# A change to a kernel

A Trainium2 kernel in Tile. Each change is traced through the code before it is run; then its result is given, and at the end why.

## The reference

~~~python
import math
import jax, jax.numpy as jnp
from jax import lax
import numpy as np
D_MODEL = 2048
BATCH = 1
SEQ = 256
DEPTH = 1
D_RNN = 2048
RNN_BLOCKS = 16
RNN_BLOCK_W = D_RNN // RNN_BLOCKS
CONV_W = 4
LRU_C = 8.0
HEAD_DIM = 128
HEADS_PER_GROUP = 8
DILATED_GROUPS = ((128, 1), (512, 4), (2048, 16))
N_GROUPS = len(DILATED_GROUPS)
N_ATTN_HEADS = N_GROUPS * HEADS_PER_GROUP
D_QKV = N_ATTN_HEADS * HEAD_DIM
D_ATTN_OUT = HEADS_PER_GROUP * HEAD_DIM
ATTN_BLOCK = 128
ROPE_THETA = 500000.0
ROT_DIM = HEAD_DIM // 4
NORM_EPS = 1e-6
SPLIT_SIZES = (D_RNN, D_RNN, D_QKV, D_QKV, D_QKV, D_ATTN_OUT, D_MODEL, D_MODEL)
D_IN_TOTAL = 2 * D_RNN + 3 * D_QKV + D_ATTN_OUT + 2 * D_MODEL
kernel_name = "hybrid_rglru_dilated_attn_block"
def rms_norm(x, g):
    xf = x.astype(jnp.float32)
    y = xf * lax.rsqrt(jnp.mean(xf * xf, axis=-1, keepdims=True) + NORM_EPS)
    return (y * g.astype(jnp.float32)).astype(x.dtype)
def split_columns(p):
    offs, acc = [], 0
    for s in SPLIT_SIZES[:-1]:
        acc += s
        offs.append(acc)
    return jnp.split(p, offs, axis=-1)
def partial_rope(t, pos):
    half = ROT_DIM // 2
    inv = jnp.exp(-math.log(ROPE_THETA) * jnp.arange(half, dtype=jnp.float32) * (2.0 / ROT_DIM))
    ang = pos.astype(jnp.float32)[:, None] * inv[None, :]
    cos = jnp.cos(ang)[None, :, None, :]
    sin = jnp.sin(ang)[None, :, None, :]
    tr = t[..., :ROT_DIM].astype(jnp.float32)
    t1, t2 = tr[..., :half], tr[..., half:]
    rot = jnp.concatenate([t1 * cos - t2 * sin, t2 * cos + t1 * sin], axis=-1)
    return jnp.concatenate([rot.astype(t.dtype), t[..., ROT_DIM:]], axis=-1)
def rg_lru(u, conv_w, conv_b, w_rg, b_rg, w_ig, b_ig, lru_lambda):
    B, S, C = u.shape
    xc = lax.conv_general_dilated(
        u, conv_w[:, None, :].astype(u.dtype), window_strides=(1,), padding=[(CONV_W - 1, 0)],
        dimension_numbers=("NWC", "WIO", "NWC"), feature_group_count=C) + conv_b
    xb = xc.reshape(B, S, RNN_BLOCKS, RNN_BLOCK_W)
    r = jax.nn.sigmoid(jnp.einsum('bsnc,ncd->bsnd', xb, w_rg).reshape(B, S, C) + b_rg)
    i = jax.nn.sigmoid(jnp.einsum('bsnc,ncd->bsnd', xb, w_ig).reshape(B, S, C) + b_ig)
    log_a = -LRU_C * r.astype(jnp.float32) * jax.nn.softplus(-lru_lambda.astype(jnp.float32))
    a = jnp.exp(log_a)
    b = jnp.sqrt(-jnp.expm1(2.0 * log_a)) * (i * xc).astype(jnp.float32)
    def combine(left, right):
        a1, b1 = left
        a2, b2 = right
        return a1 * a2, a2 * b1 + b2
    _, h = lax.associative_scan(combine, (a, b), axis=1)
    return h.astype(u.dtype)
def dilated_group_attention(q, k, v, window, dilation):
    B, S, H, D = q.shape
    L = S // dilation
    steps = window // dilation
    n_blk = -(-L // ATTN_BLOCK)
    Lp = n_blk * ATTN_BLOCK
    def to_blocks(t):
        t = t.reshape(B, L, dilation, H, D).transpose(0, 2, 1, 3, 4)
        t = jnp.pad(t, ((0, 0), (0, 0), (0, Lp - L), (0, 0), (0, 0)))
        return t.reshape(B, dilation, n_blk, ATTN_BLOCK, H, D)
    def with_prev(t):
        prev = jnp.pad(t, ((0, 0), (0, 0), (1, 0), (0, 0), (0, 0), (0, 0)))[:, :, :-1]
        return jnp.concatenate([prev, t], axis=3)
    qb = to_blocks(q).astype(jnp.float32)
    kk = with_prev(to_blocks(k)).astype(jnp.float32)
    vv = with_prev(to_blocks(v)).astype(jnp.float32)
    s = jnp.einsum('brnqhd,brnkhd->brnhqk', qb, kk) * (D ** -0.5)
    qi = jnp.arange(ATTN_BLOCK)[:, None]
    kj = jnp.arange(2 * ATTN_BLOCK)[None, :]
    dist = qi + ATTN_BLOCK - kj
    key_pos = jnp.arange(n_blk)[:, None, None] * ATTN_BLOCK + kj[None] - ATTN_BLOCK
    valid = (dist >= 0)[None] & (dist <= steps)[None] & (key_pos >= 0)
    s = jnp.where(valid[None, None, :, None], s, -1e30)
    m = jnp.max(s, axis=-1)
    p = jnp.exp(s - m[..., None])
    l = jnp.sum(p, axis=-1)
    o = jnp.einsum('brnhqk,brnkhd->brnqhd', p, vv) / jnp.swapaxes(l, -1, -2)[..., None]
    log_den = jnp.swapaxes(m + jnp.log(l), -1, -2)
    def from_blocks(t):
        rest = t.shape[4:]
        t = t.reshape((B, dilation, Lp) + rest)[:, :, :L]
        t = jnp.moveaxis(t, 1, 2)
        return t.reshape((B, S) + rest)
    return from_blocks(o), from_blocks(log_den)
def setup_inputs(seed: int = 0) -> dict:
    key = jax.random.key(seed)
    ks = jax.random.split(key, 16)
    f32 = jnp.float32
    nrm = lambda k, shape, scale: jax.random.normal(k, shape, f32) * scale
    u = jax.random.uniform(ks[8], (DEPTH, D_RNN), f32, 0.9, 0.999)
    s = u ** (1.0 / LRU_C)
    lru_lambda = jnp.log(s) - jnp.log1p(-s)
    return {
        "x": jax.random.normal(ks[0], (BATCH, SEQ, D_MODEL), f32),
        "ln_pre_g": 1.0 + nrm(ks[1], (DEPTH, D_MODEL), 0.02),
        "w_in": nrm(ks[2], (DEPTH, D_MODEL, D_IN_TOTAL), D_MODEL ** -0.5),
        "conv_w": nrm(ks[3], (DEPTH, CONV_W, D_RNN), CONV_W ** -0.5),
        "conv_b": nrm(ks[4], (DEPTH, D_RNN), 0.02),
        "w_rg": nrm(ks[5], (DEPTH, RNN_BLOCKS, RNN_BLOCK_W, RNN_BLOCK_W), RNN_BLOCK_W ** -0.5),
        "b_rg": nrm(ks[6], (DEPTH, D_RNN), 0.02),
        "w_ig": nrm(ks[7], (DEPTH, RNN_BLOCKS, RNN_BLOCK_W, RNN_BLOCK_W), RNN_BLOCK_W ** -0.5),
        "b_ig": nrm(ks[9], (DEPTH, D_RNN), 0.02),
        "lru_lambda": lru_lambda,
        "w_rnn_out": nrm(ks[10], (DEPTH, D_RNN, D_MODEL), D_RNN ** -0.5),
        "w_attn_out": nrm(ks[11], (DEPTH, D_ATTN_OUT, D_MODEL), D_ATTN_OUT ** -0.5),
        "w_o": nrm(ks[12], (DEPTH, D_MODEL, D_MODEL), D_MODEL ** -0.5),
        "ln_post_g": 1.0 + nrm(ks[13], (DEPTH, D_MODEL), 0.02),
    }
def reference(x, ln_pre_g, w_in, conv_w, conv_b, w_rg, b_rg, w_ig, b_ig, lru_lambda,
              w_rnn_out, w_attn_out, w_o, ln_post_g):
    B, S, _ = x.shape
    pos = jnp.arange(S)
    for layer in range(DEPTH):
        h = rms_norm(x, ln_pre_g[layer])
        proj = jnp.einsum('bsd,de->bse', h, w_in[layer])
        rnn_x, rnn_gate, q, k, v, attn_gate, g_rnn, g_attn = split_columns(proj)
        hr = rg_lru(rnn_x, conv_w[layer], conv_b[layer], w_rg[layer], b_rg[layer],
                    w_ig[layer], b_ig[layer], lru_lambda[layer])
        y_rnn = jnp.einsum('bsc,cd->bsd', hr * jax.nn.silu(rnn_gate), w_rnn_out[layer])
        q = partial_rope(q.reshape(B, S, N_ATTN_HEADS, HEAD_DIM), pos)
        k = partial_rope(k.reshape(B, S, N_ATTN_HEADS, HEAD_DIM), pos)
        v = v.reshape(B, S, N_ATTN_HEADS, HEAD_DIM)
        q = q.reshape(B, S, N_GROUPS, HEADS_PER_GROUP, HEAD_DIM)
        k = k.reshape(B, S, N_GROUPS, HEADS_PER_GROUP, HEAD_DIM)
        v = v.reshape(B, S, N_GROUPS, HEADS_PER_GROUP, HEAD_DIM)
        outs, dens = [], []
        for g, (window, dilation) in enumerate(DILATED_GROUPS):
            o_g, d_g = dilated_group_attention(q[:, :, g], k[:, :, g], v[:, :, g], window, dilation)
            outs.append(o_g)
            dens.append(d_g)
        alpha = jax.nn.softmax(jnp.stack(dens, axis=0), axis=0)
        o = jnp.sum(alpha[..., None] * jnp.stack(outs, axis=0), axis=0)
        o = o.reshape(B, S, D_ATTN_OUT).astype(x.dtype)
        y_attn = jnp.einsum('bsc,cd->bsd', o * jax.nn.silu(attn_gate), w_attn_out[layer])
        merged = jax.nn.sigmoid(g_rnn) * y_rnn + jax.nn.sigmoid(g_attn) * y_attn
        y = jnp.einsum('bsd,de->bse', merged, w_o[layer])
        x = x + rms_norm(y, ln_post_g[layer])
    return x
_drawn_inputs = setup_inputs
def setup_inputs(seed=0):
    import zlib
    import numpy as np
    out = dict(_drawn_inputs(seed))
    spreads = {}
    factors = {'b_rg': 8.0, 'b_ig': 8.0, 'ln_post_g': 3.925}
    for name, (base, spread) in spreads.items():
        noise = np.random.default_rng([zlib.crc32(name.encode()), seed]).standard_normal(out[name].shape)
        drawn = base * np.exp(spread * noise) if base else spread * noise
        out[name] = __import__('jax').numpy.asarray(drawn.astype(out[name].dtype))
    for name, factor in factors.items():
        out[name] = (out[name] * factor).astype(out[name].dtype)
    return out
~~~

## The kernel

This version passes the check below.

~~~python
import math
from contextlib import ExitStack
import concourse.bass as bass
import concourse.tile as tile
from concourse import mybir
from concourse._compat import with_exitstack
F32 = mybir.dt.float32
F32R = mybir.dt.float32r
AF = mybir.ActivationFunctionType
ALU = mybir.AluOpType
AX = mybir.AxisListType
P = 128
D = 2048
S = 256
NK = D // P
GRP = 512
HD = 128
NH = 8
NG = 3
ROT = 32
EPS = 1e-6
SCALE = HD ** -0.5
OFF_RX = 0
OFF_RG = 2048
OFF_Q = 4096
OFF_K = OFF_Q + 3072
OFF_V = OFF_K + 3072
OFF_AG = OFF_V + 3072
OFF_GR = OFF_AG + 1024
OFF_GA = OFF_GR + 2048
CW, CB, BR, BI, LAM, GP = 0, 4, 5, 6, 7, 8
NPAR = 9
WARM = 15
AHEAD = 3
@with_exitstack
def hybrid_block(ctx: ExitStack, tc: tile.TileContext, x, xt, par, g_post, w_in, w_rg, w_ig,
                 w_rnn_out, w_attn_out, w_o, masks, trig, out):
    nc = tc.nc
    ctx.enter_context(tc.manual_schedule(engines={mybir.EngineType.SP, mybir.EngineType.PE, mybir.EngineType.Activation, mybir.EngineType.DVE,
                                          mybir.EngineType.Pool}))
    const = ctx.enter_context(tc.tile_pool(name="const", bufs=1))
    big = ctx.enter_context(tc.tile_pool(name="big", bufs=1))
    raw = ctx.enter_context(tc.tile_pool(name="raw", bufs=3))
    spl = ctx.enter_context(tc.tile_pool(name="spl", bufs=4))
    work = ctx.enter_context(tc.tile_pool(name="work", bufs=2))
    ps_acc = ctx.enter_context(tc.tile_pool(name="ps_acc", bufs=2, space=bass.MemoryType.PSUM))
    ps_aux = ctx.enter_context(tc.tile_pool(name="ps_aux", bufs=4, space=bass.MemoryType.PSUM))
    NBIG = 28
    def bigt(name, dt=F32):
        return big.tile([P, 1024], dt, name=name, tag="big", bufs=NBIG)
    def split(src, name, eng=None):
        h, l = bigt(f"{name}h", F32R), bigt(f"{name}l", F32R)
        nc.scalar.activation(h, src, AF.Copy)
        (eng or nc.vector).tensor_tensor(l, src, h.bitcast(F32), op=ALU.subtract)
        return h, l
    def turn(dst, srcs, name):
        tr = work.tile([P, 2, 4, P], F32, name=f"tr{name}", tag="turn")
        for t in range(2):
            nc.vector.transpose(tr[:, t].rearrange("p e n -> p (e n)"), srcs[t])
        d4 = dst.rearrange("p (t b n) -> p t b n", t=2, b=4)
        for b in range(4):
            yield 1.0
            for e in range(4):
                nc.sync.dma_start(d4[e * 32:(e + 1) * 32, :, b, :], tr[b * 32:(b + 1) * 32, :, e, :])
    def split_turned(t, name):
        h, l = bigt(f"{name}h", F32R), bigt(f"{name}l", F32R)
        src, h4, l4 = (a.rearrange(f"p ({o}) -> p u c i", u=8, c=4, i=32)
                       for a, o in ((t, "u c i"), (h, "c u i"), (l, "c u i")))
        nc.scalar.activation(h4, src, AF.Copy)
        nc.vector.tensor_tensor(l4, src, h4.bitcast(F32), op=ALU.subtract)
        return h, l
    jobs = []
    now = [0]
    def tick():
        now[0] += 1
        heavy = True
        for job in list(jobs):
            if job[0] <= now[0] and (heavy or job[2]):
                heavy = heavy and job[2]
                step(job)
    def step(job):
        try:
            d = next(job[1])
            job[2] = isinstance(d, float)
            job[0] = now[0] + int(d)
        except StopIteration:
            jobs.remove(job)
    def spawn(gen):
        job = [now[0], gen, False]
        jobs.append(job)
        step(job)
    def finish_jobs():
        while jobs:
            tick()
    ones = const.tile([P, P], F32, name="ones")
    nc.gpsimd.memset(ones, 1.0)
    warm = ps_aux.tile([P, GRP], F32, name="warm", tag="aux")
    for _ in range(WARM):
        nc.tensor.matmul(warm[:, 0:P], ones, ones, start=True, stop=True)
    par_sb = const.tile([P, NPAR, NK], F32, name="par_sb")
    xh, xl = [], []
    sq = [bigt("sq0"), bigt("sq1")]
    nc.sync.dma_start(par_sb, par)
    def load_x(q, n):
        t, h, l = bigt(f"xr{q}"), bigt(f"xh{q}", F32R), bigt(f"xl{q}", F32R)
        for k0 in range(0, 4, n):
            r0 = q * 512 + k0 * P
            nc.sync.dma_start(t[:, k0 * S:(k0 + n) * S].rearrange("p (k n) -> p k n", n=S),
                              xt[r0:r0 + n * P, :].rearrange("(k p) n -> p k n", p=P))
            yield
        for k in range(4):
            s = slice(k * S, (k + 1) * S)
            gk = par_sb[:, GP, q * 4 + k:q * 4 + k + 1]
            nc.scalar.activation(h[:, s], t[:, s], AF.Copy, scale=gk)
            nc.vector.scalar_tensor_tensor(l[:, s], t[:, s], gk, h[:, s].bitcast(F32), op0=ALU.mult, op1=ALU.subtract)
            xh.append(h[:, s])
            xl.append(l[:, s])
            if k == 3:
                nc.gpsimd.tensor_tensor(sq[min(q, 1)], t, t, op=ALU.mult)
                if q:
                    nc.gpsimd.tensor_tensor(sq[0], sq[0], sq[1], op=ALU.add)
            if (k + 1) % n == 0 or n == 4:
                yield
    plan = []
    for half in range(2):
        for g in range(NG):
            c0 = g * 1024 + half * GRP
            plan += [(w_in, OFF_Q + c0, NK, f"q{g}{half}"), (w_in, OFF_K + c0, NK, f"k{g}{half}")]
        plan += [(w_in, OFF_V + g * 1024 + half * GRP, NK, f"v{g}{half}") for g in range(NG)]
        plan.append((w_in, OFF_AG + half * GRP, NK, f"ag{half}"))
    plan += [(w_in, OFF_GA + j * GRP, NK, f"ga{j}") for j in range(4)]
    for j in range(4):
        plan += [(w_in, OFF_RX + j * GRP, NK, f"rx{j}"), (w_in, OFF_RG + j * GRP, NK, f"rg{j}")]
        if j < 2:
            plan += [(w_attn_out, jj * GRP, 8, f"ao{jj}") for jj in (2 * j, 2 * j + 1)]
        elif j == 2:
            plan.append((w_in, OFF_GR, NK, "gr0"))
    plan += [(w_in, OFF_GR + j * GRP, NK, f"gr{j}") for j in range(1, 4)]
    plan += [(w_rnn_out, j * GRP, NK, f"ro{j}") for j in range(4)]
    plan += [(w_o, j * GRP, range(3), f"o{j}") for j in range(2)] + [(w_o, j * GRP, [3], f"o{j}") for j in range(2)]
    plan += [(w_o, j * GRP, NK, f"o{j}") for j in range(2, 4)]
    def raw_stream():
        first = True
        for w, col0, nk, tag in plan:
            for kq in range(nk // 4) if isinstance(nk, int) else nk:
                t = raw.tile([P, 4, GRP], F32, name=f"raw_{tag}_{kq}", tag="raw")
                n = 4 if not first else 1 if kq == 0 else 2
                xs = load_x(kq, n) if first else iter(())
                for k0 in range(0, 4, n):
                    next(xs, None)
                    r0 = (kq * 4 + k0) * P
                    nc.sync.dma_start(t[:, k0:k0 + n, :], w[r0:r0 + n * P, col0:col0 + GRP]
                                      .rearrange("(k p) n -> p k n", p=P))
                yield tag, kq * 4, n, t, xs
            first = False
    def weight_stream():
        raws, queue = raw_stream(), []
        while True:
            while len(queue) < 3:
                r = next(raws, None)
                if r is None:
                    break
                queue.append(r)
            if not queue:
                return
            tag, kk0, n, t, xs = queue[0]
            for k in range(0, 4, 2):
                h = spl.tile([P, 2, GRP], F32R, name=f"wh_{tag}_{kk0 + k}", tag="wh")
                l = spl.tile([P, 2, GRP], F32R, name=f"wl_{tag}_{kk0 + k}", tag="wl")
                m = min(n, 2)
                for i in range(0, 2, m):
                    next(xs, None)
                    src = t[:, k + i:k + i + m, :]
                    nc.scalar.activation(h[:, i:i + m, :], src, AF.Copy)
                    nc.vector.tensor_tensor(l[:, i:i + m, :], src, h[:, i:i + m, :].bitcast(F32), op=ALU.subtract)
                if k == 2:
                    queue.pop(0)
                    for r in raws:
                        queue.append(r)
                        break
                yield tag, kk0 + k, [(h[:, kk, :], l[:, kk, :]) for kk in range(2)]
    stream = weight_stream()
    ready = []
    def next_pair(tag):
        while len(ready) <= AHEAD:
            p = next(stream, None)
            if p is None:
                break
            ready.append(p)
        p = ready.pop(0)
        assert p[0] == tag
        return p[1], p[2]
    def mm_tok(acc, t, k, lh, ll, wh, wl, nk):
        ts = slice(t * P, (t + 1) * P)
        acc = acc[t] if isinstance(acc, list) else acc[:, t, :]
        nc.tensor.matmul(acc, lh[k][:, ts], wh, start=(k == 0), stop=False)
        nc.tensor.matmul(acc, lh[k][:, ts], wl, start=False, stop=False)
        nc.tensor.matmul(acc, ll[k][:, ts], wh, start=False, stop=(k == nk - 1))
    def proj_tok(lh, ll, nk, tag, acc=None, steps=None):
        if acc is None:
            acc = ps_acc.tile([P, 2, GRP], F32, name=f"acc_{tag}", tag="acc")
        for _ in range(steps or nk // 2):
            k0, pair = next_pair(tag)
            for kk, (wh, wl) in enumerate(pair):
                for t in range(2):
                    mm_tok(acc, t, k0 + kk, lh, ll, wh, wl, nk)
            tick()
        return acc
    def proj_chan(tag):
        acc = ps_acc.tile([P, 4, S], F32, name=f"acc_{tag}", tag="acc")
        for _ in range(NK // 2):
            k0, pair = next_pair(tag)
            for kk, (wh, wl) in enumerate(pair):
                k = k0 + kk
                for c in range(4):
                    cs = slice(c * P, (c + 1) * P)
                    nc.tensor.matmul(acc[:, c, :], wh[:, cs], xh[k], start=(k == 0 and c % 2 == 0),
                                     stop=False, skip_group_check=True)
                    nc.tensor.matmul(acc[:, c, :], wh[:, cs], xl[k], start=False, stop=False,
                                     skip_group_check=True)
                    nc.tensor.matmul(acc[:, c, :], wl[:, cs], xh[k], start=False, stop=(k == NK - 1),
                                     skip_group_check=True)
            tick()
        return acc
    mask_sb = const.tile([P, 2, GRP], F32, name="mask_sb")
    trig_sb = const.tile([P, 2, 2, ROT], F32, name="trig_sb")
    rstd = const.tile([P, 2], F32, name="rstd")
    rstd_bc = const.tile([P, S], F32, name="rstd_bc")
    def norm_stats(kind, acc):
        s = sq[0]
        nc.gpsimd.tensor_tensor(s[:, 0:512], s[:, 0:512], s[:, 512:1024], op=ALU.add)
        nc.gpsimd.tensor_tensor(s[:, 0:256], s[:, 0:256], s[:, 256:512], op=ALU.add)
        yield 5
        pb = ps_aux.tile([P, 512], F32, name="pb", tag="aux")
        nc.tensor.matmul(pb[:, 0:S], ones, s[:, 0:S], start=True, stop=True)
        for t in range(2):
            nc.tensor.matmul(pb[:, S + t:S + t + 1], s[:, t * P:(t + 1) * P], ones[:, 0:1], start=False, stop=True,
                             skip_group_check=True)
        for dst, src in ((rstd_bc, pb[:, 0:S]), (rstd, pb[:, S:S + 2])):
            nc.vector.tensor_scalar(dst, src, 1.0 / D, EPS, op0=ALU.mult, op1=ALU.add)
        for dst in (rstd_bc, rstd):
            nc.scalar.activation(dst, dst, AF.Sqrt)
            nc.vector.reciprocal(dst, dst)
        yield 1
        yield from qk_group(kind, 0, 0, acc)
    sp = const.tile([P, 4, NK], F32, name="sp")
    def softplus():
        lam = par_sb[:, LAM, :]
        e, z, z2, acc = (sp[:, i, :] for i in range(4))
        yield 3
        nc.vector.tensor_scalar(z, lam, -1.0, None, op0=ALU.mult)
        nc.vector.tensor_tensor(z, z, lam, op=ALU.max)
        nc.scalar.activation(e, z, AF.Exp, scale=-1.0)
        yield 1
        nc.vector.tensor_scalar(z, e, 2.0, None, op0=ALU.add)
        nc.vector.reciprocal(z, z)
        nc.vector.tensor_tensor(z, z, e, op=ALU.mult)
        nc.vector.tensor_tensor(z2, z, z, op=ALU.mult)
        nc.vector.tensor_scalar(acc, z2, 1.0 / 19, 1.0 / 17, op0=ALU.mult, op1=ALU.add)
        for n in (15, 13, 11, 9, 7, 5, 3, 1):
            nc.vector.tensor_tensor(acc, acc, z2, op=ALU.mult)
            nc.vector.tensor_scalar(acc, acc, 1.0 / n, None, op0=ALU.add)
            if n % 4 == 3:
                yield 2
        nc.vector.tensor_tensor(acc, acc, z, op=ALU.mult)
        nc.vector.tensor_scalar(e, lam, -1.0, 0.0, op0=ALU.mult, op1=ALU.max)
        nc.vector.scalar_tensor_tensor(e, acc, 2.0, e, op0=ALU.mult, op1=ALU.add)
        nc.vector.tensor_scalar(e, e, -8.0, None, op0=ALU.mult)
    def natural(ap):
        return ap.rearrange("p (l q r) -> p r q l", l=16, q=4, r=4)
    def classes(ap):
        return ap.rearrange("p (r q l) -> p r q l", l=16, q=4, r=4)
    hsv = {}
    def load_gates(j):
        gw = bigt(f"gw{j}")
        for i, w in enumerate((w_rg, w_ig)):
            nc.sync.dma_start(gw[:, i * 512:(i + 1) * 512].rearrange("p (n d) -> p n d", d=P),
                              w[j * 4:j * 4 + 4].rearrange("n c d -> c n d"))
        return gw
    def rnn_front(j, acc, gw, nsp):
        u, xc = bigt(f"u{j}"), bigt(f"xc{j}")
        for c in range(4):
            cs = slice(c * S, (c + 1) * S)
            nc.vector.tensor_tensor(natural(u[:, cs]), classes(acc[:, c, :]), classes(rstd_bc), op=ALU.mult)
        gwh, gwl = split(gw, f"gw{j}", nc.gpsimd)
        for c in range(4):
            yield 1
            n, c0 = j * 4 + c, c * S
            def pp(i):
                return par_sb[:, i, n:n + 1]
            nc.gpsimd.tensor_scalar(xc[:, c0:c0 + S], u[:, c0:c0 + S], pp(CW + 3), pp(CB), op0=ALU.mult, op1=ALU.add)
            for back in (1, 2, 3):
                nc.vector.scalar_tensor_tensor(xc[:, c0 + back:c0 + S], u[:, c0:c0 + S - back], pp(CW + 3 - back),
                                               xc[:, c0 + back:c0 + S], op0=ALU.mult, op1=ALU.add)
        yield 1
        xch, xcl = split(xc, f"xc{j}")
        yield 2
        rt, it = bigt(f"rt{j}"), bigt(f"it{j}")
        for c in range(4):
            if c:
                yield 1
            n = j * 4 + c
            cs = slice(c * S, (c + 1) * S)
            pg = ps_aux.tile([P, 2, S], F32, name=f"pg{n}", tag="aux")
            for i in range(2):
                ws = slice((i * 4 + c) * P, (i * 4 + c + 1) * P)
                nc.tensor.matmul(pg[:, i, :], gwh[:, ws], xch[:, cs], start=(i == 0), stop=False, skip_group_check=True)
                nc.tensor.matmul(pg[:, i, :], gwh[:, ws], xcl[:, cs], start=False, stop=False, skip_group_check=True)
                nc.tensor.matmul(pg[:, i, :], gwl[:, ws], xch[:, cs], start=False, stop=True, skip_group_check=True)
            nc.scalar.activation(rt[:, cs], pg[:, 0, :], AF.Sigmoid, bias=par_sb[:, BR, n:n + 1])
            nc.scalar.activation(it[:, cs], pg[:, 1, :], AF.Sigmoid, bias=par_sb[:, BI, n:n + 1])
        nc.gpsimd.tensor_tensor(it, it, xc, op=ALU.mult)
        yield 1
        a, th = bigt(f"a{j}"), bigt(f"th{j}")
        for c in range(4):
            if c == 2:
                yield 2
            n = j * 4 + c
            cs = slice(c * S, (c + 1) * S)
            nc.scalar.activation(a[:, cs], rt[:, cs], AF.Exp, scale=nsp[:, n:n + 1])
            nc.scalar.activation(th[:, cs], rt[:, cs], AF.Tanh, scale=nsp[:, n:n + 1])
        nc.gpsimd.tensor_tensor(rt, a, a, op=ALU.mult)
        yield 2
        nc.vector.scalar_tensor_tensor(th, rt, 1.0, th, op0=ALU.add, op1=ALU.mult)
        yield 1
        nc.scalar.activation(th, th, AF.Sqrt, scale=-1.0)
        yield 2
        nc.vector.tensor_tensor(it, it, th, op=ALU.mult)
        yield 1
        h = bigt(f"h{j}")
        hsv[j] = h
        for c in range(4):
            cs = slice(c * S, (c + 1) * S)
            nc.vector.tensor_tensor_scan(h[:, cs], a[:, cs], it[:, cs], 0.0, ALU.mult, ALU.add)
    rnn_h, rnn_l = {}, {}
    def rnn_back(j, acc):
        z = bigt(f"z{j}")
        z4 = z.rearrange("p (c n) -> p c n", n=S)
        nc.vector.tensor_tensor(z4, acc, rstd_bc.unsqueeze(1).to_broadcast([P, 4, S]), op=ALU.mult)
        sg = bigt(f"sg{j}")
        nc.scalar.activation(sg, z, AF.Sigmoid)
        nc.gpsimd.tensor_tensor(z, z, sg, op=ALU.mult)
        yield 2
        while j not in hsv:
            yield 1
        yield 1
        for c in range(4):
            cs = slice(c * S, (c + 1) * S)
            nc.vector.tensor_tensor(classes(z[:, cs]), classes(z[:, cs]), natural(hsv[j][:, cs]), op=ALU.mult)
        yield 1
        h, l = split(z, f"rn{j}", nc.gpsimd)
        for c in range(4):
            rnn_h[j * 4 + c] = h[:, c * S:(c + 1) * S]
            rnn_l[j * 4 + c] = l[:, c * S:(c + 1) * S]
    qkv = {}
    def qk_group(kind, g, half, acc):
        tr = bigt(f"{kind}T{g}{half}")
        hf = ROT // 2
        rs = []
        for t in range(2):
            if t:
                yield 1
            r = work.tile([P, 4, 4, 32], F32, name=f"{kind}r{g}{half}{t}", tag="rope")
            nc.scalar.activation(r.rearrange("p e h j -> p h e j"), acc[:, t, :].rearrange("p (h e j) -> p h e j", h=4, e=4),
                                 AF.Copy, scale=rstd[:, t:t + 1])
            m = work.tile([P, 2, 4, ROT], F32, name=f"{kind}m{g}{half}{t}", tag="ropem")
            rot = r[:, 0]
            cosb = trig_sb[:, t, 0, :].unsqueeze(1).to_broadcast([P, 4, ROT])
            nc.vector.tensor_tensor(m[:, 0], rot, cosb, op=ALU.mult)
            for o in range(2):
                sn = trig_sb[:, t, 1, o * hf:(o + 1) * hf].unsqueeze(1).to_broadcast([P, 4, hf])
                nc.vector.tensor_tensor(m[:, 1, :, o * hf:(o + 1) * hf], rot[:, :, (1 - o) * hf:(2 - o) * hf], sn,
                                        op=ALU.mult)
            nc.vector.tensor_tensor(rot, m[:, 0], m[:, 1], op=ALU.add)
            rs.append(r.rearrange("p e h j -> p (e h j)"))
        yield from turn(tr, rs, f"{kind}{g}{half}")
        yield 3
        if g == 0:
            qkv[kind, g, half] = tuple(a.rearrange("p (c n) -> p c n", c=4) for a in split_turned(tr, f"{kind}s{half}"))
        elif kind == "q":
            q = bigt(f"qc{g}{half}")
            nc.gpsimd.tensor_copy(q.rearrange("p (h u i) -> p u h i", h=4, u=8), tr.rearrange("p (u h i) -> p u h i", u=8, h=4))
            qkv[kind, g, half] = q.rearrange("p (h n) -> p h n", h=4)
        else:
            qkv[kind, g, half] = tr.rearrange("p (t b h i) -> p t b h i", t=2, b=4, h=4)
    def v_group(g, half, acc):
        v = bigt(f"v{g}{half}")
        v4 = v.rearrange("p (t h d) -> p t h d", t=2, d=HD)
        for t in range(2):
            nc.scalar.activation(v4[:, t].rearrange("p h d -> p (h d)"), acc[:, t, :], AF.Copy,
                                 scale=rstd[:, t:t + 1])
        qkv["v", g, half] = v4
    sgate = {}
    def attn_gate(half, acc):
        z = bigt(f"agz{half}")
        sg = bigt(f"ags{half}")
        z3, s3 = (a.rearrange("p (t n) -> p t n", n=GRP) for a in (z, sg))
        for t in range(2):
            nc.scalar.activation(z3[:, t], acc[:, t, :], AF.Copy, scale=rstd[:, t:t + 1])
            nc.scalar.activation(s3[:, t], acc[:, t, :], AF.Sigmoid, scale=rstd[:, t:t + 1])
        nc.vector.tensor_tensor(z, z, sg, op=ALU.mult)
        sgate[half] = z3
    prob, rden = {}, {}
    def scores(half, hh):
        h = half * 4 + hh
        rden[h] = const.tile([P, 2, 4], F32, name=f"rd{h}")
        (qh, ql), (kh, kl) = qkv["q", 0, half], qkv["k", 0, half]
        exs = []
        for t in range(2):
            if t:
                yield 1
            ts = slice(t * P, (t + 1) * P)
            st = rden[h][:, t]
            ss = ps_aux.tile([P, GRP], F32, name=f"ss{h}{t}", tag="aux")
            nc.tensor.matmul(ss[:, :S], qh[:, hh, ts], kh[:, hh, :], start=True, stop=False)
            nc.tensor.matmul(ss[:, :S], qh[:, hh, ts], kl[:, hh, :], start=False, stop=False)
            nc.tensor.matmul(ss[:, :S], ql[:, hh, ts], kh[:, hh, :], start=False, stop=True)
            for g in (1, 2):
                nc.tensor.matmul(ss[:, (g + 1) * P:(g + 2) * P], qkv["q", g, half][:, hh, ts],
                                 qkv["k", g, half][:, t, :, hh, :], start=True, stop=True)
            sm = work.tile([P, GRP], F32, name=f"sm{h}{t}", tag="sm")
            nc.vector.tensor_tensor_reduce(out=sm, in0=ss, in1=mask_sb[:, t], scale=1.0, scalar=-3e38, op0=ALU.add,
                                           op1=ALU.max, accum_out=st[:, 0:1])
            nc.vector.tensor_scalar(st[:, 1:2], st[:, 0:1], -SCALE, None, op0=ALU.mult)
            ex = work.tile([P, GRP], F32, name=f"ex{h}{t}", tag="ex")
            nc.scalar.activation(ex.rearrange("p (e c j) -> p c e j", e=4, c=4),
                                 sm.rearrange("p (c e j) -> p c e j", c=4, e=4),
                                 AF.Exp, bias=st[:, 1:2], scale=SCALE, accum_out=st[:, 2:3])
            exs.append(ex)
        yield 1
        nc.vector.reciprocal(rden[h][:, :, 3:4], rden[h][:, :, 2:3])
        pt = bigt(f"pt{h}")
        yield from turn(pt, exs, f"p{h}")
        yield 3
        prob[h] = bigt(f"pr{h}").rearrange("p (t c n) -> p t c n", t=2, c=4)
        for t in range(2):
            nc.gpsimd.tensor_copy(prob[h][:, t].rearrange("p c (b i) -> p b c i", b=4),
                                  pt[:, t * GRP:(t + 1) * GRP].rearrange("p (b c i) -> p b c i", b=4, c=4))
    aoh, aol = {}, {}
    og = {}
    def weighted(half, hh):
        h = half * 4 + hh
        if hh == 0:
            og[half] = [work.tile([P, 4, 4, 32], F32, name=f"og{half}{t}", tag="og") for t in range(2)]
        oo = ps_aux.tile([P, GRP], F32, name=f"oo{h}", tag="aux")
        for t in range(2):
            ts = slice(t * P, (t + 1) * P)
            for c, (g, kt) in enumerate(((0, 0), (0, 1), (1, t), (2, t))):
                nc.tensor.matmul(oo[:, ts], prob[h][:, t, c, :], qkv["v", g, half][:, kt, hh, :],
                                 start=(c == 0 and t == 0), stop=(c == 3), skip_group_check=True)
        for t in range(2):
            ts = slice(t * P, (t + 1) * P)
            nc.vector.scalar_tensor_tensor(og[half][t][:, :, hh, :], oo[:, ts].rearrange("p (e j) -> p e j", e=4),
                                           rden[h][:, t, 3:4],
                                           sgate[half][:, t, hh * HD:(hh + 1) * HD].rearrange("p (e j) -> p e j", e=4),
                                           op0=ALU.mult, op1=ALU.mult)
        if hh == 3:
            yield 1
            ot = bigt(f"ot{half}")
            yield from turn(ot, [o.rearrange("p e h j -> p (e h j)") for o in og[half]], f"o{half}")
            yield 3
            h, l = split_turned(ot, f"at{half}")
            for c in range(4):
                aoh[half * 4 + c], aol[half * 4 + c] = (a[:, c * S:(c + 1) * S] for a in (h, l))
    def after(n, gen):
        yield n
        yield from gen
    for half in range(2):
        for g in range(NG):
            if half == 0 and g == 0:
                spawn(norm_stats("q", proj_tok(xh, xl, NK, "q00")))
                nc.sync.dma_start(trig_sb, trig)
                nc.sync.dma_start(mask_sb, masks)
                spawn(qk_group("k", g, half, proj_tok(xh, xl, NK, "k00")))
            else:
                spawn(qk_group("q", g, half, proj_tok(xh, xl, NK, f"q{g}{half}")))
                spawn(qk_group("k", g, half, proj_tok(xh, xl, NK, f"k{g}{half}")))
        for hh in range(4):
            spawn(after(9, scores(half, hh)))
        for g in range(NG):
            v_group(g, half, proj_tok(xh, xl, NK, f"v{g}{half}"))
        attn_gate(half, proj_tok(xh, xl, NK, f"ag{half}"))
        for hh in range(4):
            spawn(after(2, weighted(half, hh)))
    def gate(j, nm):
        acc = proj_tok(xh, xl, NK, f"{nm}{j}")
        s = bigt(f"{nm}{j}").rearrange("p (t n) -> p t n", n=GRP)
        for t in range(2):
            nc.scalar.activation(s[:, t], acc[:, t, :], AF.Sigmoid, scale=rstd[:, t:t + 1])
        return s
    nsp = sp[:, 0, :]
    spawn(after(2, softplus()))
    ya = [gate(j, "ga") for j in range(4)]
    finish_jobs()
    def y_attn(j):
        acc = proj_tok(aoh, aol, 8, f"ao{j}")
        for t in range(2):
            nc.vector.tensor_tensor(ya[j][:, t], acc[:, t, :], ya[j][:, t], op=ALU.mult)
    gr = []
    for j in range(4):
        gw = load_gates(j)
        spawn(rnn_front(j, proj_chan(f"rx{j}"), gw, nsp))
        spawn(rnn_back(j, proj_chan(f"rg{j}")))
        if j < 2:
            y_attn(2 * j)
            y_attn(2 * j + 1)
        elif j == 2:
            gr.append(gate(0, "gr"))
    for j in range(1, 4):
        gr.append(gate(j, "gr"))
    finish_jobs()
    mh, ml = {}, {}
    def merge(j, acc):
        m3, mt, ms = gr[j], bigt(f"mt{j}"), []
        for t in range(2):
            if t:
                yield 1
            nc.vector.tensor_tensor(m3[:, t], acc[:, t, :], m3[:, t], op=ALU.mult)
            m = work.tile([P, GRP], F32, name=f"m{j}{t}", tag="ex")
            nc.vector.tensor_tensor(m.rearrange("p (e c j) -> p c e j", e=4, c=4), *(
                a[:, t].rearrange("p (c e j) -> p c e j", c=4, e=4) for a in (m3, ya[j])), op=ALU.add)
            ms.append(m)
        yield from turn(mt, ms, f"m{j}")
        yield 3
        h, l = split_turned(mt, f"m{j}")
        for c in range(4):
            mh[j * 4 + c], ml[j * 4 + c] = (a[:, c * S:(c + 1) * S] for a in (h, l))
    gp = [bigt(f"gp{i}") for i in range(2)]
    xres = [[bigt(f"xres{t}{i}") for i in range(2)] for t in range(2)]
    def load_last():
        for i in range(2):
            nc.sync.dma_start(gp[i], g_post[i * 1024:(i + 1) * 1024].partition_broadcast(P))
            yield 5
        for t in range(2):
            for i in range(2):
                nc.sync.dma_start(xres[t][i], x[t * P:(t + 1) * P, i * 1024:(i + 1) * 1024])
                yield 4
    for j in range(4):
        spawn(merge(j, proj_tok(rnn_h, rnn_l, NK, f"ro{j}")))
    spawn(after(2, load_last()))
    y = [[bigt(f"y{t}{i}") for i in range(2)] for t in range(2)]
    fin = const.tile([P, 2, 8], F32, name="fin")
    eps = const.tile([P, 1], F32, name="eps")
    nc.gpsimd.memset(eps, EPS)
    def square(j, t, acc):
        s2 = work.tile([P, GRP], F32, name=f"sq{j}{t}", tag="sm")
        nc.scalar.activation(s2, acc, AF.Square, accum_out=fin[:, t, j:j + 1])
    def gain(j, t, acc):
        cs = slice((j % 2) * GRP, (j % 2 + 1) * GRP)
        nc.vector.tensor_tensor(y[t][j // 2][:, cs], acc, gp[j // 2][:, cs], op=ALU.mult)
    def last(t, acc):
        f = fin[:, t]
        square(3, t, acc)
        nc.vector.tensor_scalar(f[:, 5:6], f[:, 3:4], f[:, 4:5], 1.0 / D, op0=ALU.add, op1=ALU.mult)
        nc.scalar.activation(f[:, 6:7], f[:, 5:6], AF.Sqrt, bias=eps)
        gain(3, t, acc)
        nc.vector.reciprocal(f[:, 7:8], f[:, 6:7])
        for j in (1, 0, 2, 3):
            cs = slice((j % 2) * GRP, (j % 2 + 1) * GRP)
            yj, xj = y[t][j // 2][:, cs], xres[t][j // 2][:, cs]
            if j == 0:
                nc.scalar.activation(yj, yj, AF.Copy, scale=f[:, 7:8])
                nc.gpsimd.tensor_tensor(yj, yj, xj, op=ALU.add)
            else:
                nc.vector.scalar_tensor_tensor(yj, yj, f[:, 7:8], xj, op0=ALU.mult, op1=ALU.add)
        for j in (1, 2, 0, 3):
            cs = slice((j % 2) * GRP, (j % 2 + 1) * GRP)
            nc.sync.dma_start(out[t * P:(t + 1) * P, j * GRP:(j + 1) * GRP], y[t][j // 2][:, cs])
    accs = [proj_tok(mh, ml, NK, f"o{j}", steps=6) for j in range(2)]
    for j in range(3):
        acc = proj_tok(mh, ml, NK, f"o{j}", *((accs[j], 2) if j < 2 else ()))
        for t in range(2):
            square(j, t, acc[:, t, :])
            gain(j, t, acc[:, t, :])
    finish_jobs()
    for t in range(2):
        nc.vector.tensor_reduce(fin[:, t, 4:5], fin[:, t, 0:3], axis=AX.X, op=ALU.add)
    acc = [ps_aux.tile([P, GRP], F32, name=f"acc_o3{t}", tag="aux") for t in range(2)]
    held = []
    for i in range(NK // 2):
        k0, pair = next_pair("o3")
        if i < NK // 4:
            for kk, (wh, wl) in enumerate(pair):
                for t in range(2):
                    mm_tok(acc, t, k0 + kk, mh, ml, wh, wl, NK)
        else:
            held.append((k0, pair))
    for t in range(2):
        for k0, pair in held:
            for kk, (wh, wl) in enumerate(pair):
                mm_tok(acc, t, k0 + kk, mh, ml, wh, wl, NK)
        last(t, acc[t])
_INS = ["x", "xt", "par", "g_post", "w_in", "w_rg", "w_ig", "w_rnn_out", "w_attn_out", "w_o", "masks", "trig"]
def _constants():
    import numpy as np
    n = np.arange(S)
    tok = (n // 64) + 4 * ((n % 64) // 16) + 16 * (n % 16)
    masks = np.full((2, P, GRP), -1e30, np.float32)
    for t in range(2):
        q = tok[t * P:(t + 1) * P][:, None]
        own = tok[t * P:(t + 1) * P][None, :]
        d0 = q - tok[None, :]
        d1 = q - own
        masks[t, :, :S][(d0 >= 0) & (d0 <= 128)] = 0.0
        masks[t, :, S:S + P][(d1 >= 0) & (d1 % 4 == 0) & (d1 <= 512)] = 0.0
        masks[t, :, S + P:][(d1 >= 0) & (d1 % 16 == 0) & (d1 <= 2048)] = 0.0
    half = ROT // 2
    inv = np.exp(np.float32(-math.log(500000.0)) * np.arange(half, dtype=np.float32) * np.float32(2.0 / ROT))
    ang = tok.astype(np.float32)[:, None] * inv[None, :].astype(np.float32)
    cos, sin = np.cos(ang), np.sin(ang)
    trig = np.stack([np.concatenate([cos, cos], 1), np.concatenate([-sin, sin], 1)], 1).astype(np.float32)
    trig = trig.reshape(2, P, 2, ROT).transpose(1, 0, 2, 3)
    return np.ascontiguousarray(masks.transpose(1, 0, 2)), np.ascontiguousarray(trig)
def kernel(x, ln_pre_g, w_in, conv_w, conv_b, w_rg, b_rg, w_ig, b_ig, lru_lambda,
           w_rnn_out, w_attn_out, w_o, ln_post_g):
    import numpy as np
    import concourse.bacc as bacc
    from concourse.bass_utils import run_bass_kernel_spmd as run
    x = np.asarray(x)
    xp = np.ascontiguousarray(x[0].reshape(16, 4, 4, D).transpose(2, 1, 0, 3).reshape(S, D))
    rows = [np.asarray(conv_w)[0], np.asarray(conv_b), np.asarray(b_rg), np.asarray(b_ig),
            np.asarray(lru_lambda), np.asarray(ln_pre_g)]
    par = np.concatenate(rows, 0).reshape(NPAR, NK, P).transpose(2, 0, 1)
    masks, trig = _constants()
    given = {
        "x": xp, "xt": xp.T, "par": par, "g_post": np.asarray(ln_post_g)[0], "w_in": np.asarray(w_in)[0],
        "w_rg": np.asarray(w_rg)[0], "w_ig": np.asarray(w_ig)[0], "w_rnn_out": np.asarray(w_rnn_out)[0],
        "w_attn_out": np.asarray(w_attn_out)[0], "w_o": np.asarray(w_o)[0], "masks": masks, "trig": trig,
    }
    nc = bacc.Bacc("TRN2", target_bir_lowering=False, num_devices=1)
    arrays, args = {}, []
    for name in _INS:
        a = np.ascontiguousarray(given[name])
        arrays[f"in_{name}_dram"] = a
        args.append(nc.dram_tensor(f"in_{name}_dram", a.shape, mybir.dt.from_np(a.dtype), kind="ExternalInput").ap())
    args.append(nc.dram_tensor("out_0_dram", (S, D), F32, kind="ExternalOutput").ap())
    with tile.TileContext(nc, schedule_with_timeline_sim=True) as tc:
        hybrid_block(tc, *args)
    r = run(nc, [arrays], core_ids=[0])
    got = r.results[0]["out_0_dram"]
    return np.ascontiguousarray(got.reshape(4, 4, 16, D).transpose(2, 1, 0, 3)).reshape(1, S, D)
~~~

## The check

Each version is built for the chip and then run in the instruction-level simulator with its race detector on. The run must end, and the outputs must be finite and agree with the reference within bounds. A version can fail by a data race, a semaphore race, a deadlock, NaN or inf, wrong values, a read of memory that it has not written, or a refusal by the build. The simulator fills memory that was never written with NaN and refuses most reads of bytes that still belong to an earlier tile. Tile gives a tile its slot at its first write; tiles of one tag take their slots in the order in which the code first writes them, while other ready work may be reordered; a deadlock over slots is found when the kernel is built.

## Change 1, to the kernel above

~~~diff
--- before.py
+++ after.py
@@ -374,7 +374,7 @@
             nc.vector.tensor_tensor(rot, m[:, 0], m[:, 1], op=ALU.add)
             rs.append(r.rearrange("p e h j -> p (e h j)"))
         yield from turn(tr, rs, f"{kind}{g}{half}")
-        yield 3
+        yield 5
         if g == 0:
             qkv[kind, g, half] = tuple(a.rearrange("p (c n) -> p c n", c=4) for a in split_turned(tr, f"{kind}s{half}"))
         elif kind == "q":
@@ -403,6 +403,8 @@
     prob, rden = {}, {}
     def scores(half, hh):
         h = half * 4 + hh
+        while ("k", 2, half) not in qkv or ("q", 2, half) not in qkv:
+            yield 1
         rden[h] = const.tile([P, 2, 4], F32, name=f"rd{h}")
         (qh, ql), (kh, kl) = qkv["q", 0, half], qkv["k", 0, half]
         exs = []
@@ -476,7 +478,7 @@
                 spawn(qk_group("q", g, half, proj_tok(xh, xl, NK, f"q{g}{half}")))
                 spawn(qk_group("k", g, half, proj_tok(xh, xl, NK, f"k{g}{half}")))
         for hh in range(4):
-            spawn(after(9, scores(half, hh)))
+            spawn(after(3, scores(half, hh)))
         for g in range(NG):
             v_group(g, half, proj_tok(xh, xl, NK, f"v{g}{half}"))
         attn_gate(half, proj_tok(xh, xl, NK, f"ag{half}"))
@@ -540,8 +542,6 @@
     spawn(after(2, load_last()))
     y = [[bigt(f"y{t}{i}") for i in range(2)] for t in range(2)]
     fin = const.tile([P, 2, 8], F32, name="fin")
-    eps = const.tile([P, 1], F32, name="eps")
-    nc.gpsimd.memset(eps, EPS)
     def square(j, t, acc):
         s2 = work.tile([P, GRP], F32, name=f"sq{j}{t}", tag="sm")
         nc.scalar.activation(s2, acc, AF.Square, accum_out=fin[:, t, j:j + 1])
@@ -551,21 +551,22 @@
     def last(t, acc):
         f = fin[:, t]
         square(3, t, acc)
-        nc.vector.tensor_scalar(f[:, 5:6], f[:, 3:4], f[:, 4:5], 1.0 / D, op0=ALU.add, op1=ALU.mult)
-        nc.scalar.activation(f[:, 6:7], f[:, 5:6], AF.Sqrt, bias=eps)
-        gain(3, t, acc)
-        nc.vector.reciprocal(f[:, 7:8], f[:, 6:7])
-        for j in (1, 0, 2, 3):
-            cs = slice((j % 2) * GRP, (j % 2 + 1) * GRP)
+        nc.scalar.activation(f[:, 5:6], f[:, 3:4], AF.Sqrt, bias=f[:, 4:5], scale=1.0 / D)
+        nc.vector.reciprocal(f[:, 6:7], f[:, 5:6])
+        hw = GRP // 2
+        for j, c0, c1 in ((1, 0, hw), (1, hw, GRP), (0, 0, GRP), (2, 0, GRP), (3, 0, GRP)):
+            if j == 3:
+                gain(3, t, acc)
+            cs = slice((j % 2) * GRP + c0, (j % 2) * GRP + c1)
             yj, xj = y[t][j // 2][:, cs], xres[t][j // 2][:, cs]
             if j == 0:
-                nc.scalar.activation(yj, yj, AF.Copy, scale=f[:, 7:8])
+                nc.scalar.activation(yj, yj, AF.Copy, scale=f[:, 6:7])
                 nc.gpsimd.tensor_tensor(yj, yj, xj, op=ALU.add)
             else:
-                nc.vector.scalar_tensor_tensor(yj, yj, f[:, 7:8], xj, op0=ALU.mult, op1=ALU.add)
-        for j in (1, 2, 0, 3):
-            cs = slice((j % 2) * GRP, (j % 2 + 1) * GRP)
-            nc.sync.dma_start(out[t * P:(t + 1) * P, j * GRP:(j + 1) * GRP], y[t][j // 2][:, cs])
+                nc.vector.scalar_tensor_tensor(yj, yj, f[:, 6:7], xj, op0=ALU.mult, op1=ALU.add)
+        for j, c0, c1 in ((1, 0, hw), (1, hw, GRP), (2, 0, GRP), (0, 0, GRP), (3, 0, GRP)):
+            cs = slice((j % 2) * GRP + c0, (j % 2) * GRP + c1)
+            nc.sync.dma_start(out[t * P:(t + 1) * P, j * GRP + c0:j * GRP + c1], y[t][j // 2][:, cs])
     accs = [proj_tok(mh, ml, NK, f"o{j}", steps=6) for j in range(2)]
     for j in range(3):
         acc = proj_tok(mh, ml, NK, f"o{j}", *((accs[j], 2) if j < 2 else ()))
~~~

### Trace

1. The diff, hunk by hunk.
   - `qk_group`: `yield 3` becomes `yield 5` after the `turn` DMAs. It touches job timing and the first-write time of the tiles `{kind}s..h/l` and `qc..` under tag `big`.
   - `scores`: a new poll, `while ("k", 2, half) not in qkv or ("q", 2, half) not in qkv: yield 1`.
   - Spawn: `after(9, scores(...))` becomes `after(3, ...)`.
   - The const tile `eps` and its memset are removed.
   - `last`: the `tensor_scalar` into `f[:, 5:6]` is removed. Sqrt now reads `f[:, 3:4]` with `bias=f[:, 4:5], scale=1.0 / D`, and the reciprocal goes to column 6. `gain(3, ...)` moves into the loop. Group 1 is split into two halves of 256 columns, for both the combine and the output DMA.

2. Poll and scheduler: can the poll starve the job it waits for? `tick` walks `jobs` in spawn order and lets one non-float job run per tick, since `heavy = heavy and job[2]`. Let k2's accumulation finish at tick N.
   - k2 steps at N (t=0) and at N+1 (t=1, then the first `yield 1.0` inside `turn`). Its float steps fall at N+2 to N+5, and the last one meets `yield 5`. It sets `qkv["k", 2, half]` at N+10.
   - q2 was spawned at N-8 and sets its key at N+2.
   - The four score jobs come after k2 in the list, so at N+10 k2 takes the heavy step first. hh=0 leaves its poll at N+11.
   Polls by hh=0 from N+3 to N+10 block hh=1 to hh=3 only, and the float steps of k2 are never blocked. There is no starvation.

3. Is `prob[h]` present when `weighted` reads it? A missing key would stop the build.
   - hh=0: heavy steps N+11, N+12, N+13; float steps N+14 to N+17; copy at N+20.
   - hh=1: N+14 to N+16, floats to N+20, copy at N+23.
   - hh=2: N+17 to N+19, floats to N+23, copy at N+26.
   - hh=3: N+20 goes to hh=0's copy, so its heavy steps are N+21, N+22 and, after hh=1's copy at N+23, N+24. Its floats end at N+28 and its copy comes at N+31.
   Three v groups and the gate take 4 × 8 = 32 ticks, so `weighted` is spawned at N+32 and starts at N+34 through `after(2, ...)`. Every `prob` key exists by then, with three ticks to spare. Other reads of `qkv` in `scores` are of groups 0 and 1, set earlier than group 2.

4. Do the slots of tag `big` (28) still suffice with the later scores? In half 1 near N+21 the live tiles are 8 for `xh`/`xl`, 2 for the half-0 attention output, 8 for q and k, 2 for v, two or three `pt`, and one or two `pr`. That is 23 to 25, below 28. q and k fall free once hh=3's second score matmuls run at N+22, before v2 is written at N+24. Later peak: 8 + 2 + 3 v + 2 gate + 4 `pr` + a `pt` or two, about 21. No slot wait closes on itself. The `turn`, `sm` and `ex` tags keep their order within each job.

5. Turned data: do the split and copy still read complete data? `yield 5` only postpones `split_turned` or the copy behind the same DMAs, and Tile orders the reader after those writes through its tracked dependencies. Closed by `yield from turn(tr, rs, ...)` standing before it.

6. `eps` removal: does any read remain? Its only reader was `bias=eps` in `last`, which is replaced. The first normalisation uses the immediate `EPS` in `tensor_scalar`. The name closes.

7. Operands of the new Sqrt: `bias=f[:, 4:5]` is a [128,1] fp32 SBUF operand, and scale is an immediate. The Trainium skill gives ACTIVATE as func(scale * in + bias), with either as immediate or per-partition pointer. It is legal. `f[:, 3:4]` is written by `square(3, t, acc)` just before, as `accum_out`; `f[:, 4:5]` is written by the `tensor_reduce` before the o3 matmuls. Column 5 goes from Sqrt to reciprocal and column 6 from reciprocal to the combines, so all are written before read.

8. What value does column 4 hold? The old line computed `(f3 + f4) * (1.0 / D)` and then added eps as the Sqrt bias. The new line computes f3 * (1/D) + f4. This is right only if f4 already carries 1/D (and eps). The writer is
   `nc.vector.tensor_reduce(fin[:, t, 4:5], fin[:, t, 0:3], axis=AX.X, op=ALU.add)`
   and it lies past the last hunk, which ends at `acc = proj_tok(mh, ml, NK, f"o{j}", ...)`, so it is unaltered.
   Are its inputs scaled? Columns 0 to 2 come from `nc.scalar.activation(s2, acc, AF.Square, accum_out=fin[:, t, j:j + 1])`, with no scale, and `square` is untouched too. So f4 is the raw sum of squares over 1536 columns.

9. Size of the error. Let m be the mean of y². Then f4 ≈ 1536 m and f3/D ≈ 512 m / 2048 = 0.25 m. The root is about sqrt(1536.25 m), near 39.2 sqrt(m), where the correct one is sqrt(m). `f[:, 6:7]` is thus about 39 times too small. With `ln_post_g` near 3.925, the normed term should have magnitude near 3.9 per element and comes out near 0.1, so the output is almost x alone. The operand is positive, so neither Sqrt nor reciprocal makes NaN or inf. The lost eps of 1e-6 is negligible beside this.

10. Rest of `last`. Coverage: group 1 as columns 0:256 and 256:512 of its slice, groups 0, 2, 3 whole; all 2048 output columns are written once for each t. `gain(3, ...)` runs at j == 3, before its combine and DMA, and writes `y[t][1][:, 512:1024]`, which no earlier j touches; j=2 uses 0:512. DMAs read tiles after their combines. ScalarE's square and VectorE's gain both read the acc bank; Tile serializes any same-bank pair of two engines within a tensor. No fault is added here.

11. Weighing. The job timing, slots and coverage close: the riskiest of them is `prob[h]` at N+31 against N+34. The missing 1/D on `f[:, 4:5]` is certain on every schedule and hits every row of the output, finite and far outside any sensible bound. The forecast is that the build and run end without a race, and that the comparison finds wrong values.

Verdict before the run: it gives wrong values (chance of passing: 2 in 100).

### Result

The version gave wrong values.

~~~text
output 0 (1, 256, 2048): relative error 9.445e-01 (under 2e-2 is asked for); farthest at (0, 235, 563): -0.5559081435203552 for -19.182113647460938
~~~

## Trying a fix

Steps 8 and 9 found it: `f[:, 4:5]` enters the Sqrt as an unscaled sum. Relative error 9.445e-01, with -0.556 where -19.182 is due, fits the roughly 39-fold shrinkage. The repair must put 1/D and EPS into column 4 where it is written, keeping the shortened tail.

~~~diff
--- before.py
+++ after.py
@@ -577,4 +577,5 @@
     for t in range(2):
         nc.vector.tensor_reduce(fin[:, t, 4:5], fin[:, t, 0:3], axis=AX.X, op=ALU.add)
+        nc.vector.tensor_scalar(fin[:, t, 4:5], fin[:, t, 4:5], 1.0 / D, EPS, op0=ALU.mult, op1=ALU.add)
     acc = [ps_aux.tile([P, GRP], F32, name=f"acc_o3{t}", tag="aux") for t in range(2)]
     held = []
~~~

The Sqrt then receives f3/D + f4/D + EPS, the mean square plus epsilon. The added instruction works in place on one column, takes immediates as `norm_stats` does, and Tile orders it between the reduce and the Sqrt. No tile or slot is added. A second fault hidden in the later scores or the split tail is possible but unlikely: a 39-fold shrinkage of a term near 3.9 beside x of unit size predicts a relative error of about 0.944, all that was reported. Chance of passing: 96 in 100.

The patched version passed the check.

The pass confirms the cause; the arithmetic of the forecast was borne out by the relative error of the failed run. The patched version was not run on a chip. The patch cures the fault and keeps the whole change; it gives up only one small VectorE instruction per `t`, placed ahead of the o3 matmuls. By the arithmetic (not run), folding the scale into `square`, as the root of `1.0 / D` because Square takes the scaled input, would also mend it, if the Sqrt's own `scale=1.0 / D` is dropped and `EPS` is added to column 4; with both scales kept, column 3 would be scaled twice. The poll, the delays and the split halves were never run alone.

## Why change 1 failed

The rule is the formula on the Trainium skill's ScalarE page, cited in step 7: the scale multiplies the input and the bias is added as it stands. Before the change, `tensor_scalar` added columns 3 and 4 first and multiplied their sum by `1.0 / D`, so a raw partial sum was right in column 4. The values would be wrong on a chip too, since the code's arithmetic is the same there (not run).

The trace in hindsight. Steps 7 to 9 decided it, and the run bore them out.

Step 2 is false at "Polls by hh=0 from N+3 to N+10": k2 takes the heavy step at N+10, so the last failed poll is at N+9.

Step 4 is false in its later peak, "a `pt` or two, about 21": by the trace's own ticks the last `pt` is copied at N+31 and the gate tiles come at N+32, so the count in code order is 8 + 2 + 3 + 2 + 4 = 19.

Neither changes a finding. The patched version keeps the poll, delays, split halves and moved `gain`, so its pass shows no fault in those under the check.

To carry over. When a scale and an offset are folded into one ACTIVATE whose bias is a computed column, check that the column's writer already carries the scale and the epsilon, since the scale multiplies only the input.
